# A change to a kernel

A Trainium2 kernel in raw Bass for eight cores. Each change is traced through the code before it is run; then its result is given, and at the end why.

## The inputs

From the reference program:

~~~python
D_MODEL = 1024
BATCH = 1
SEQ = 1024
DEPTH = 2
CHUNK = 64
N_EVEN = (DEPTH + 1) // 2
N_ODD = DEPTH // 2
D_FF = 4 * D_MODEL
RMS_EPS = 1e-6
RET_WIDTH = D_MODEL // 2
RET_HEADS = 4
RET_HEAD_DIM = RET_WIDTH // RET_HEADS
RET_ROPE_BASE = 10000.0
GN_EPS = 1e-5
POOL_WIDTH = D_MODEL - RET_WIDTH
POOL_WINDOWS = (2, 4, 8, 16)
POOL_GROUPS = len(POOL_WINDOWS)
POOL_GROUP_DIM = POOL_WIDTH // POOL_GROUPS
AB_IN_WIDTH = 4 * RET_WIDTH + POOL_WIDTH
AB_OUT_WIDTH = RET_WIDTH + POOL_WIDTH
ATT_HEADS = 16
ATT_HEAD_DIM = D_MODEL // ATT_HEADS
LEFT_CHUNKS = 8
BAND = (LEFT_CHUNKS + 1) * CHUNK
REL_CLIP = 128
N_REL = 2 * REL_CLIP + 1
NEG_INF = -1e30
kernel_name = "hybrid_retention_pool_chunkattn_trunk"
_drawn_inputs = setup_inputs
def setup_inputs(seed: int = 0) -> dict:
    key = jax.random.key(seed)
    ks = jax.random.split(key, 16)
    f32 = jnp.float32
    def nrm(k, shape, scale):
        return jax.random.normal(k, shape, f32) * scale
    return {
        "x": nrm(ks[0], (BATCH, SEQ, D_MODEL), 1.0),
        "mix_norm": 1.0 + nrm(ks[1], (DEPTH, D_MODEL), 0.05),
        "ffn_norm": 1.0 + nrm(ks[2], (DEPTH, D_MODEL), 0.05),
        "w_ffn_in": nrm(ks[3], (DEPTH, D_MODEL, D_FF), D_MODEL ** -0.5),
        "w_ffn_out": nrm(ks[4], (DEPTH, D_FF, D_MODEL), D_FF ** -0.5),
        "ab_w_in": nrm(ks[5], (N_EVEN, D_MODEL, AB_IN_WIDTH), D_MODEL ** -0.5),
        "ab_gn_gain": 1.0 + nrm(ks[6], (N_EVEN, RET_WIDTH), 0.05),
        "ab_w_pool": nrm(ks[7], (N_EVEN, POOL_GROUPS, POOL_GROUP_DIM, POOL_GROUP_DIM), POOL_GROUP_DIM ** -0.5),
        "ab_pool_scale": 1.0 + nrm(ks[8], (N_EVEN, POOL_WIDTH), 0.1),
        "ab_w_out": nrm(ks[9], (N_EVEN, AB_OUT_WIDTH, D_MODEL), AB_OUT_WIDTH ** -0.5),
        "c_w_qkv": nrm(ks[10], (N_ODD, D_MODEL, 3 * D_MODEL), D_MODEL ** -0.5),
        "c_rel_bias": nrm(ks[11], (N_ODD, ATT_HEADS, N_REL), 0.5),
        "c_w_out": nrm(ks[12], (N_ODD, D_MODEL, D_MODEL), D_MODEL ** -0.5),
        "final_norm": 1.0 + nrm(ks[13], (D_MODEL,), 0.05),
    }
def setup_inputs(seed=0):
    import zlib
    import numpy as np
    out = dict(_drawn_inputs(seed))
    spreads = {}
    factors = {'ab_gn_gain': 2.897, 'c_rel_bias': 2.669}
    for name, (base, spread) in spreads.items():
        noise = np.random.default_rng([zlib.crc32(name.encode()), seed]).standard_normal(out[name].shape)
        drawn = base * np.exp(spread * noise) if base else spread * noise
        out[name] = __import__('jax').numpy.asarray(drawn.astype(out[name].dtype))
    for name, factor in factors.items():
        out[name] = (out[name] * factor).astype(out[name].dtype)
    return out
~~~

## The kernel

This version passes the check below. Parts that the changes do not touch are left out, as marked.

~~~python
from contextlib import ExitStack
import concourse.bass as bass
from concourse import mybir
CORES = 8
P = 128
D = 1024
S = 1024
KT = D // P
OWN = S // CORES
CHUNK = 64
BACK = 8 * CHUNK
WIN = BACK + OWN
PRE = S - WIN
WB, PB = WIN // P, PRE // P
HW = WIN // 2
BANK = 512
RET_HEADS = 4
POOL_WINDOWS = (16, 8, 4, 2)
GROUPS = len(POOL_WINDOWS)
HALO = max(POOL_WINDOWS)
EDGE = max(POOL_WINDOWS)
FB = 4
PAIRS = 8
DH = 64
TURNED = ((3, (0, 1)), (5, (2, 3)), (6, (4, 5)), (7, (6,)), (None, (7,)))
TURNED_IN = {g: i for i, (g, _) in enumerate(TURNED)}
OUT1 = [(j, half) for j in range(KT // 2 - 2) for half in (0, 1)] + [
    (j, half) for half in (0, 1) for j in (KT // 2 - 2, KT // 2 - 1)]
RMS_EPS = 1e-6
GN_EPS = 1e-5
MASKED = -1e30
RET_TURN = 5
WARM_UP = 14
KB = PB + WB - 1
U_V0 = 0
U_K0 = U_V0 + KT // 2
U_HEAD = U_K0 + RET_HEADS
# ... lines 38 to 40 left out
U_VQ = U_K1 + 1
# ... lines 42 to 45 left out
N_UNITS = U_BACK1 + KT * FB
RAW, SPARE, IN_X, IN_G, ONCE = 4, 2, 4, 2, 4
U_SPARE, U_IN_X, U_IN_G = U_VQ + 4, U_K1B + 4, U_OUT1 + 6
SLOTS, IN_G_SLOTS, MORE_SLOTS = 3, 2, 4
U_IN_G_SLOTS, U_KEYS_SLOT, U_MORE_SLOTS = U_OUT1 + 2, U_IN1 + 2, U_IN1 + 3
PARTS = ((0, BANK), (BANK, BANK // 2), (BANK + BANK // 2, BANK // 2))
LAST_PARTS = ((0,), (1, 2))
Y_CUT = 384
AHEAD = 5
IN1 = [(j, p) for js in ((0, 1), *((j,) for j in range(2, 2 * FB))) for ps in ((0, 1), (2, 3)) for j in js for p in ps]
IN1_END = [max(n for n, (i, _) in enumerate(IN1) if i == j) for j in range(2 * FB)]
HIDDEN_TURN, HIDDEN_HI = 4, 5
C_K0 = 0
C_HEAD = C_K0 + RET_HEADS
# ... lines 60 to 62 left out
PAIRS_FB = KT // 2
PRODUCTS = 7 * PAIRS_FB
SUMS = ("M5", "M7", "M6", "M3")
MINUS = ("M6", "M7", "M4")
HALF_SLOTS = 2 * SLOTS
EARLY = HALF_SLOTS - 1
def product_order():
    order = []
    for j in range(PAIRS_FB - 1):
        order += [(j, "M1"), (j, "M5"), (j, "M2")] + [(j - 1, "M4")] * (j > 0) + [(j, "M6"), (j, "M3"), (j, "M7")]
    j = PAIRS_FB - 1
    return order + [(j, "M1"), (j, "M5"), (j - 1, "M4"), (j, "M6"), (j, "M2"), (j, "M7"), (j, "M3"), (j, "M4")]
ORDER = product_order()
AT = {jm: x for x, jm in enumerate(ORDER)}
T_ID = 0
T_GN = T_ID + P
T_PS = T_GN + RET_HEADS
T_CNT = T_PS + GROUPS
T_KD = T_CNT + GROUPS * WB * EDGE
T_ALL = T_KD + RET_HEADS * KB
F32 = mybir.dt.float32
F32R = mybir.dt.float32r
ALU = mybir.AluOpType
ACT = mybir.ActivationFunctionType
AX = mybir.AxisListType
class Chain:
    def __init__(self, eng, sem):
        self.eng, self.sem, self.k = eng, sem, 0
    def link(self, ins):
        ins.then_inc(self.sem, 1)
        self.k += 1
        self.eng.wait_ge(self.sem, self.k)
def is_up(u):
    return U_MLP0 <= u < U_K1 and (u - U_MLP0) // KT % 2 == 0
def whole(n):
    return sum(not is_up(u) for u in range(n))
def places(first, more, skip_up=False):
    free, made, taken, products = [(i, None, N_UNITS) for i in range(first)], first, [], []
    for u in range(N_UNITS):
# ... lines 102 to 112 left out
        place, before, times = free.pop(0)
# ... lines 114 to 117 left out
LAND = places(RAW, {U_SPARE: SPARE * [N_UNITS], U_IN_X: IN_X * [N_UNITS], U_IN_G: IN_G * [N_UNITS] + ONCE * [1]})
SPLIT, HALF_SPLIT = places(SLOTS, {U_IN_G_SLOTS: IN_G_SLOTS * [2], U_KEYS_SLOT: [N_UNITS],
                                   U_MORE_SLOTS: MORE_SLOTS * [N_UNITS]}, skip_up=True)
def landing(u):
    return 1 if LAND[u][1] is None else landing(LAND[u][1]) + 1
def halves(x):
    return x.rearrange("p (c n) -> p c n", c=2)
def trunk(nc, weights, x_in, gains_in, small, rot, decay, w_pool, bias_in, gain_in, out):
    with ExitStack() as ctx:
        def sb(name, shape, dt=F32):
            return ctx.enter_context(nc.sbuf_tensor(name, shape, dt))
        def sem(name):
            return ctx.enter_context(nc.semaphore(name))
        def place():
            return (nc.sbuf_base + 31) // 32 * 32
        def alias(name, shape, dt, offset):
            return nc.alloc_sbuf_tensor_at(name, shape, dt, offset=offset)
        x_at = place()
        X = sb("X", [P, KT, WIN])
# ... lines 137 to 145 left out
        R = sb("R", [P, S])
        T = sb("T", [P, T_ALL])
# ... lines 148 to 155 left out
        KD = sb("KD", [P, RET_HEADS * KB])
# ... lines 157 to 162 left out
        M = sb("M", [P, 13952])
        PS = ctx.enter_context(nc.psum_tensor("PS", [P, 8, BANK], F32))
        PSf = PS[:, :, :].rearrange("p b n -> p (b n)")
        def m(at, n):
            return M[:, at:at + n]
        ident = T[:, T_ID:T_ID + P]
        Gp_hi = alias("Gp_hi", [P, KT, PRE], F32R, a_at)
        Gp_lo = alias("Gp_lo", [P, KT, PRE], F32R, a_at + 4 * KT * PRE)
        Xf = X[:, :, :].rearrange("p k n -> p (k n)")
        V0 = [Xf[:, BANK * b:BANK * (b + 1)] for b in range(PB + WB)]
        def a_lo(name, k, n):
            return alias(name, [P, n], F32, a_at + 4 * WIN * (KT + k))
        k_tok = a_lo("k_tok", 3, KB * P)
        kp = alias("kp", [P, PRE], F32, a_at + 4 * (WIN * (KT + 3) + KB * P))[:, :]
        state = [a_lo(f"state{h}", k, WB * P) for h, k in enumerate((5, 2, 6, 7))]
        cos, sin = m(0, S), m(1024, S)
        kT = [m(2048 + WIN * h, WIN) for h in range(RET_HEADS)]
        TR = m(4608, S)
        qT, q_dec, gate, sg, O, sq, probs = (m(5632 + WIN * i, WIN) for i in range(7))
        XP = m(5632, KT * PRE).rearrange("p (k n) -> p k n", k=KT)
        dec = m(10112, RET_HEADS * 2 * P)
        HWIN = HALO + WIN
        tok, summed = m(11136, HWIN), [m(11792, HWIN), TR[:, 0:HWIN]]
        pooled_y = m(12448, WIN)
        SQ = [TR, m(11136, S)]
        T_hi = alias("T_hi", [P, 3, PAIRS_FB, HW], F32R, m_at)
        T_lo = alias("T_lo", [P, 3, PAIRS_FB, HW], F32R, m_at + 4 * 3 * PAIRS_FB * HW)
        c_at = 6 * PAIRS_FB * HW
        c1 = [m(c_at + WIN * i, WIN) for i in (0, 1)]
        c2 = [m(c_at + WIN * (2 + i), WIN) for i in (0, 1)]
        SQ1, SS2 = [m(12160 + WIN * i, WIN) for i in (0, 1)], m(0, WIN)
        scaled = [m(c_at + WIN * (4 + i), WIN) for i in (0, 1)]
        diff, diff_g, b22_g, *t_sum = (m(c_at + WIN * 4 + HW * i, HW) for i in range(6))
        V1 = alias("V1", [P, WB, D], F32, a_at)
        ks_at = a_at + 4 * WB * D
        K_s = [[alias(f"K_s{i}{a}", [P, WIN], F32R, ks_at + 4 * WIN * (2 * i + a)) for a in (0, 1)] for i in (0, 1)]
        K_lo = [alias(f"K_lo{i}", [P, WIN], F32R, ks_at + 4 * WIN * (4 + i)) for i in (0, 1)]
        XT = m(0, D)
        Q_s = [alias(f"Q_s{a}", [P, PAIRS, P], F32R, m_at + 4 * (1024 + D * a)) for a in (0, 1)]
        Q_tok = O_tok = m(3072, D)
        AT_hi = alias("AT_hi", [P, KT, P], F32R, m_at + 4 * 4096)
        AT_lo = alias("AT_lo", [P, KT, P], F32R, m_at + 4 * 5120)
        prob = [m(6144 + WIN * i, WIN) for i in (0, 1)] + [
            alias(f"prob{i}", [P, WIN], F32, ks_at + 4 * WIN * (4 + i))[:, :] for i in (2, 3)]
        PT = [m(7424 + WIN * a, WIN) for a in (0, 1)]
        gain_row = m(8704, D)
        K_in = m(9728, WIN)
        bias = [m(10368 + WIN * i, WIN) for i in range(4)] + [Xf[:, D * IN_X:D * IN_X + WIN]]
        NBIAS = len(bias)
        N_hi = alias("N_hi", [P, KT, P], F32R, m_at + 4 * 1024)
        N_lo = alias("N_lo", [P, KT, P], F32R, m_at + 4 * 2048)
        h_relu = [m(6144 + BANK * i, BANK) for i in (0, 1)]
        h_sq = [m(7168 + BANK * i, BANK) for i in (0, 1)]
        Y = m(10752, D)
        XG = m(11776, D)
        XS = [m(9728 + BANK * i, BANK) for i in (0, 1)]
        H_hi = alias("H_hi", [P, KT * FB, P], F32R, g_at)
        H_lo = alias("H_lo", [P, KT * FB, P], F32R, g_at + 4 * KT * FB * P)
        more = [[alias(f"more{i}{lo}", [P, D], F32R, a_at + 4 * D * at) for lo, at in enumerate(pair)]
                for i, pair in enumerate(((WB, WB + 1), (0, 1), (2, 3), (WB + 2, WB + 3), (4, WB + 4)))]
        in_g_hi = alias("in_g_hi", [P, IN_G_SLOTS, D], F32R, g_at)
        in_g_lo = alias("in_g_lo", [P, IN_G_SLOTS, D], F32R, g_at + 4 * IN_G_SLOTS * D)
        in_g = alias("in_g", [P, ONCE + IN_G, D], F32, g_at + 8 * IN_G_SLOTS * D)
        def landed_at(u):
            n = LAND[u][0]
            if n < RAW:
                return raw[:, n, :]
            n -= RAW
            if n < SPARE:
                return (spare[:, :], m(12928, D))[n]
            n -= SPARE
            if n < IN_X:
                return Xf[:, D * n:D * (n + 1)]
            return in_g[:, (n - IN_X - IN_G) % (IN_G + ONCE), :]
        def raw_quarter(u, second):
            return landed_at(u).rearrange("p (m two c) -> p two m c", two=2, c=P)[:, second]
        def product_w(x, lo):
            at = BANK * (HALF_SPLIT[x][0] % 2)
            return (W_hi, W_lo)[lo][:, HALF_SPLIT[x][0] // 2, at:at + BANK]
        def blocks4(x):
            return x.rearrange("p (m c) -> p m c", c=P)
        def product_raw(fb, j, name):
            u1, u2 = up_units(fb, j)
            if name == "M5":
                return blocks4(sum5[:, :])
            return raw_quarter(u2 if name in ("M7", "M4") else u1, name in ("M2", "M3", "M4"))
        def up_units(fb, j):
            u = U_MLP0 + 2 * KT * fb + 2 * j
            return u, u + 1
        def up_bank(j, of):
            return ((4, 5, 6), (7, 2, 3))[j % 2][of]
        def up_ps(j, of):
            return PS[:, up_bank(j, of), 0:HW]
        def w_part(u, lo):
            n = SPLIT[u][0]
            if n < SLOTS:
                return (W_hi, W_lo)[lo][:, n, :]
            n -= SLOTS
            if n < IN_G_SLOTS:
                return (in_g_hi, in_g_lo)[lo][:, n, :]
            return more[n - IN_G_SLOTS][lo][:, :]
# ... lines 264 to 289 left out
        bias_landed = [sem(f"bias_landed{i}") for i in range(NBIAS)]
        s_done, negm_ready, exp_done, share_ready = sem("s_done"), sem("negm_ready"), sem("exp_done"), sem("share_ready")
        pt_done, pt_ready, o_done, o_ready = sem("pt_done"), sem("pt_ready"), sem("o_done"), sem("o_ready")
        ot_done, at_hi, at_ready = sem("ot_done"), sem("at_hi"), sem("at_ready")
# ... lines 294 to 309 left out
        def pair_of(c):
            return 2 * (c % 2)
        def window_of(c):
            return PS[:, pair_of(c):pair_of(c) + 2, 0:HW]
        def value_bank(half, b):
            return ((2, 3, 4, 0, 1), (5, 2, 3, 4, 0))[half][b]
        V1_UNITS = [(U_VQ + KT * half + 2 * j, half, j) for half in (0, 1) for j in range(KT // 2)]
        def o_ps(n):
            return PS[:, 5, HW:HW + DH] if n % 2 == 0 else PS[:, 7, P:P + DH] if n < 2 * PAIRS - 3 else PS[:, 3, 0:DH]
        def ot_ps(i):
            pairs = TURNED[i][1]
            return PS[:, 4 if i == len(TURNED) - 1 else 2, 0:P * len(pairs)], slice(pairs[0], pairs[-1] + 1)
        def turned_at(k):
            return PS[:, (2, 3, 6, 7)[k % 4], P * (k // 4):P * (k // 4 + 1)]
        PT_PS = PSf[:, 6 * BANK:6 * BANK + WIN]
        @block.sync
        def _(sp):
# ... lines 327 to 349 left out
            for u in range(KT // 2, N_UNITS):
                unit(u)
            for half, cols in enumerate((slice(0, Y_CUT), slice(Y_CUT, D))):
                sp.wait_ge(y_ready[half], 1)
                sp.dma_start(out[:, cols], Y[:, cols]).then_inc(out_landed, 16)
            sp.wait_ge(out_landed, 32)
        @block.gpsimd
# ... lines 357 to 375 left out
        def _(pe):
            def passes(u, hi, lo):
                return (w_part(u, 0), hi), (w_part(u, 0), lo), (w_part(u, 1), hi)
            def col_unit(u, c, hi, lo, first=HALO, width=HW, order=range(KT), ready=None, before={}, prior=False):
                pe.wait_ge(w_lo, whole(u + 1))
                if c < 2:
# ... lines 382 to 398 left out
                last.then_inc(unit_done, 1)
            def row_tile(to, u, kk, hi, lo, start, stop):
                cols = slice(BANK * kk, BANK * (kk + 1))
                for i, (x, w) in enumerate(((hi, 0), (lo, 0), (hi, 1))):
                    last = pe.matmul(to, x, w_part(u, w)[:, cols], start=start and i == 0, stop=stop and i == 2)
                return last
            def spread(at, cols):
                for b in range(cols.shape[1]):
                    last = pe.transpose(PSf[:, at + P * b:at + P * (b + 1)], cols[:, b:b + 1].to_broadcast([P, P]), ident)
                return last
            def norm_sums(v, blocks, bank=6):
                pe.wait_ge(ss_added, KT * (v + 1))
                for b in range(blocks):
                    at = bank * BANK + P * b
                    last = pe.transpose(PSf[:, at:at + P], (SS2 if v == 2 else R)[:, P * b:P * (b + 1)], ident)
                last.then_inc(stat_done, 1)
            def norm_spread(v, blocks, bank=6):
                pe.wait_ge(inv_ready, v + 1)
                spread(bank * BANK, R_tok[:, 0:blocks]).then_inc(spread_done, 1)
            def wide(to, w, x):
                for c in range(0, WIN, BANK):
                    n = min(BANK, WIN - c)
                    last = pe.matmul(PSf[:, to * BANK + c:to * BANK + c + n], w, x[:, c:c + n], start=True, stop=True)
                return last
            def turn_keys(h):
                pe.wait_ge(k_rot, h + 1)
                if h:
                    pe.wait_ge(state_ready, h)
                for b in range(KB):
                    of = kp[:, P * b:P * (b + 1)] if b < PB else kT[h][:, P * (b - PB):P * (b - PB + 1)]
                    last = pe.transpose(PSf[:, 6 * BANK + P * b:6 * BANK + P * (b + 1)], of, ident)
                last.then_inc(k_turned, 1)
            def states(h):
                pe.wait_ge(k_decayed, h + 1)
                for b in range(KB):
                    at = 6 * BANK + P * max(0, b - PB + 1)
                    last = pe.matmul(PSf[:, at:at + P], k_tok[:, P * b:P * (b + 1)], V0[b][:, P * h:P * (h + 1)],
                                     start=(b == 0 or b >= PB), stop=(b >= PB - 1))
                last.then_inc(state_done, 1)
            def retention(h):
                def block(x, b):
                    return x[:, P * b:P * (b + 1)]
# ... lines 441 to 443 left out
                for b in range(WB):
                    last = pe.matmul(PSf[:, 4 * BANK + P * b:4 * BANK + P * (b + 1)], block(kT[h], b), block(qT, b),
                                     start=True, stop=True)
                last.then_inc(score_done, 1)
                pe.wait_ge(q_decayed, h + 1)
# ... lines 449 to 452 left out
                for b in range(WB):
                    pe.matmul(out_ps[b], block(q_dec, b), block(state[h], b), start=(P * b % BANK == 0), stop=False)
                for b in range(WB):
                    pe.wait_ge(p_ready, WB * h + b + 1)
                    pe.matmul(out_ps[b], block(probs, b), V0[PB + b][:, P * h:P * (h + 1)], start=False,
                              stop=(b == WB - 1 or P * (b + 1) % BANK == 0)).then_inc(pv_done, 1)
            def turn_retention(h):
                pe.wait_ge(o_scaled, h + 1)
                for b in range(WB):
                    last = pe.transpose(PSf[:, 4 * BANK + P * b:4 * BANK + P * (b + 1)], O[:, P * b:P * (b + 1)], ident)
                last.then_inc(ret_turned, 1)
            def pool_product(i):
                if i == 0:
                    pe.wait_ge(wp_landed, 16)
                pe.wait_ge(pooled, i + 1)
                wide(6, WP[:, P * i:P * (i + 1)], pooled_y).then_inc(mix_done, 1)
            pe.wait_ge(const_set, 1)
            for _ in range(WARM_UP):
                pe.matmul(PS[:, 7, 0:P], warm[:, :], warm[:, :], start=True, stop=True)
            for j in range(KT // 2):
                u = U_V0 + j
# ... lines 474 to 492 left out
            for h in range(RET_HEADS):
                before = {}
                if h == 0:
                    def norm0():
                        pe.wait_ge(v_read, PB + WB)
                        norm_sums(0, PB + WB)
# ... lines 499 to 501 left out
                if h >= 2:
                    before[2] = lambda h=h: states(h - 2)
                col_unit(U_K0 + h, C_K0 + h, G_hi, G_lo, before=before, prior=True)
            for h in range(RET_HEADS):
                u, c = U_HEAD + 3 * h, C_HEAD + 3 * h
# ... lines 507 to 514 left out
            def mixed(k):
                return (head_ready, k + 1) if k < RET_HEADS else (pool_ready, k - RET_HEADS + 1)
            for n in range(KT):
                col_unit(U_OUT0 + n, C_OUT0 + n, A_hi, A_lo, first=0, order=(0, 1, 2, 4, 5, 6, 3, 7),
                         ready=mixed if n == 0 else None, before={4: lambda: pool_product(GROUPS - 1)} if n == 0 else {})
            t1, t2 = slice(HALO, HALO + HW), slice(HALO + HW, HWIN)
            def product(fb, j, name, bank, start, of, ready=None):
                x = PRODUCTS * fb + AT[j, name]
                pe.wait_ge(up_ready, x + 1)
                for m in range(PAIRS_FB):
                    if ready is not None and fb == 0 and j == 0:
                        pe.wait_ge(ready, m + 1)
                    hi, lo = of(m)
                    for i, (w, b) in enumerate(((0, hi), (0, lo), (1, hi))):
                        last = pe.matmul(up_ps(j, bank), product_w(x, w)[:, P * m:P * (m + 1)], b,
                                         start=start and m == 0 and i == 0, stop=(m == PAIRS_FB - 1 and i == 2),
                                         skip_group_check=True)
                last.then_inc(up_done, 1)
            def left(k):
                return G_hi[:, k, t1], G_lo[:, k, t1]
            def right(k):
                return G_hi[:, k, t2], G_lo[:, k, t2]
            def summed(i, m):
                return T_hi[:, i, m, :], T_lo[:, i, m, :]
            for fb in range(FB):
                for j, name in ORDER:
                    pair = PAIRS_FB * fb + j
                    c = C_MLP0 + KT * fb
                    if name == "M1":
                        if j >= 2:
                            pe.wait_ge(c21_made, pair - 1)
                        product(fb, j, name, 0, True, lambda m: left(2 * m), first_ready)
                    if name == "M5":
                        if j == 1:
                            pe.wait_ge(unit_read, c)
                        if j >= 2:
                            pe.wait_ge(c12_made, pair - 1)
                        product(fb, j, name, 2, True, lambda m: right(2 * m), first_ready)
                    if name == "M2":
                        if j >= 2:
                            pe.wait_ge(q_read, pair - 1)
                        product(fb, j, name, 1, True, lambda m: left(2 * m + 1), b2_ready)
                    if name == "M6":
                        pe.wait_ge(q_kept, pair + 1)
                        product(fb, j, name, 0, False, lambda m: summed(0, m), t2_ready)
                    if name == "M3":
                        pe.wait_ge(r_kept, pair + 1)
                        product(fb, j, name, 2, False, lambda m: right(2 * m + 1))
                    if name == "M7":
                        pe.wait_ge(u_kept, pair + 1)
                        product(fb, j, name, 0, False, lambda m: summed(1, m), t3_ready)
                    if name == "M4":
                        pe.wait_ge(c22_made, pair + 1)
                        product(fb, j, name, 0, False, lambda m: summed(2, m), t4_ready)
                    if fb == 0 and (j, name) == (0, "M7"):
                        norm_sums(1, WB, bank=0)
# ... lines 571 to 583 left out
            def turn_queries(half):
                pe.wait_ge(q1_read, half + 1)
                for g in range(PAIRS // 2):
                    at = BANK * half + P * g
                    last = pe.transpose(PS[:, 6 + half, P * g:P * (g + 1)], Q_tok[:, at:at + P], ident)
                last.then_inc(q1_turned, 1)
            def turn_own(half):
                pe.wait_ge(qs_ready, half + 1)
                for g in range(KT // 2):
                    k = KT // 2 * half + g
                    last = pe.transpose(PS[:, 6 + half, P * g:P * (g + 1)], X[:, k, BACK:WIN], ident)
                last.then_inc(x_turned, 1)
# ... lines 596 to 640 left out
            def out_tile(j, half, kk):
                u, k = U_OUT1 + OUT1.index((j, half)), 2 * j + kk
                pe.wait_ge(w_lo, whole(u + 1))
                pe.wait_ge(at_ready, [i for i, (_, pairs) in enumerate(TURNED) if k in pairs][0] + 1)
                if k == 0:
                    pe.wait_ge(unit_read, C_K1 + PAIRS)
                last = row_tile(PS[:, half, :], u, kk, AT_hi[:, k, :], AT_lo[:, k, :], start=(k == 0), stop=(k == KT - 1))
                if kk:
                    last.then_inc(unit_done, 1)
            def out_unit(j, half):
                out_tile(j, half, 0)
                out_tile(j, half, 1)
            def turn_outputs(i):
                g, pairs = TURNED[i]
                to, _ = ot_ps(i)
                pe.wait_ge(o_ready, 2 * pairs[-1] + 2)
                if g is not None:
                    pe.wait_ge(negm_ready, min(2 * g + 3, 2 * PAIRS))
                for n, k in enumerate(pairs):
                    last = pe.transpose(to[:, P * n:P * (n + 1)], O_tok[:, P * k:P * (k + 1)], ident)
                last.then_inc(ot_done, 1)
            def scores1(g, a):
                n = 2 * g + a
                if a == 0:
                    pe.wait_ge(k1_ready, g + 1)
                    if g == 0:
                        pe.wait_ge(qs_ready, 2)
                        pe.wait_ge(v1_read, 2 * WB)
                if g:
                    pe.wait_ge(negm_ready, n - 1)
                    if a and g >= 2:
                        pe.wait_ge(o_ready, n - 4)
                    elif g - 2 in TURNED_IN:
                        pe.wait_ge(at_ready, TURNED_IN[g - 2] + 1)
                rows = slice(DH * a, DH * (a + 1))
                banks = [(PS[:, 2 + 2 * a + half, 0:HW], slice(HW * half, HW * (half + 1))) for half in (0, 1)]
                for to, cols in banks:
                    pe.matmul(to, Q_s[a][:, g, :], K_s[g % 2][a][:, cols], start=True, stop=False)
                for to, cols in banks:
                    last = pe.matmul(to, Q_s[a][rows, g, :], K_lo[g % 2][rows, cols], start=False, stop=True)
                last.then_inc(s_done, 1)
            def turn_probs(g, a):
                n = 2 * g + a
                pe.wait_ge(exp_done, n + 1)
                if n:
                    pe.wait_ge(pt_ready, n)
                    if a == 0 and g < PAIRS - 1:
                        pe.wait_ge(o_ready, n)
                else:
                    pe.wait_ge(xt_copied, 2)
                for b in range(WB):
                    last = pe.transpose(PT_PS[:, P * b:P * (b + 1)], prob[n % 4][:, P * b:P * (b + 1)], ident)
                last.then_inc(pt_done, 1)
            def attend(g, a):
                n = 2 * g + a
                pe.wait_ge(pt_ready, n + 1)
                if a == 0:
                    pe.wait_ge(negm_ready, min(n + 4, 2 * PAIRS))
                cols = slice(DH * n, DH * (n + 1))
                for b in range(WB):
                    last = pe.matmul(o_ps(n), PT[a][:, P * b:P * (b + 1)], V1[:, b, cols],
                                     start=(b == 0), stop=(b == WB - 1))
                last.then_inc(o_done, 1)
            key_tiles(1, range(0, 4))
            turn_queries(1)
            key_tiles(1, range(4, KT))
            turn_own(1)
# ... lines 708 to 739 left out
            def turn_residual(half):
                pe.wait_ge(xt_added, half + 1)
                for k in range(KT // 2 * half, KT // 2 * (half + 1)):
                    pe.transpose(turned_at(k), XT[:, P * k:P * (k + 1)], ident).then_inc(n_turned, 1)
            def turn_hidden(j):
                pe.wait_ge(h_squared, j + 1)
                if j >= 2:
                    pe.wait_ge(h_ready, j - 1)
                for g in range(4):
                    last = pe.transpose(PS[:, 6 + j % 2, P * g:P * (g + 1)], h_sq[j % 2][:, P * g:P * (g + 1)], ident)
                last.then_inc(h_turned, 1)
# ... lines 751 to 781 left out
        def _(act):
            link = Chain(act, act_step).link
            def slot_free(before):
                if isinstance(before, tuple):
                    act.wait_ge(up_done, before[1] + 1)
                else:
                    act.wait_ge(unit_done, whole(before + 1))
# ... lines 789 to 801 left out
            def split(u):
                if u >= N_UNITS:
                    return
                act.wait_ge(raw_landed[LAND[u][0]], 16 * landing(u))
                before = SPLIT[u][1]
                if before is not None:
                    slot_free(before)
                elif u >= U_MORE_SLOTS:
                    act.wait_ge(o_done, 2 * PAIRS)
                elif u >= U_KEYS_SLOT:
                    act.wait_ge(s_done, 2 * PAIRS)
                elif u >= U_IN_G_SLOTS:
                    act.wait_ge(unit_done, whole(U_OUT1))
                act.copy(w_part(u, 0), landed_at(u)).then_inc(w_hi, 1)
            def square(v, k):
                if k >= 2:
                    act.wait_ge(ss_added, KT * v + k - 1)
                act.activation(SQ1[k % 2], X[:, k, :], ACT.Square).then_inc(sq_ready, 1)
            def norm_root(v, blocks):
                act.wait_ge(ss_ready, v + 1)
                act.activation(sd_tok[:, 0:blocks], ss_tok[:, 0:blocks], ACT.Sqrt, bias=eps[:, 0:1],
                               scale=1.0 / D).then_inc(sd_ready, 1)
            def norm_factor(v, width, bank=6, func=ACT.Copy):
                act.wait_ge(spread_done, v + 1)
                act.activation(R[:, 0:width], PSf[:, bank * BANK:bank * BANK + width], func).then_inc(r_ready, 1)
            def gained(v, k):
                return gains[:, KT * v + k:KT * v + k + 1]
# ... lines 829 to 846 left out
            def decay_keys(h):
                act.wait_ge(k_turned, h + 1)
                if h == 0:
                    act.wait_ge(r_ready, 1)
                else:
                    act.wait_ge(state_done, h)
                for b in range(KB):
                    at = 6 * BANK + P * b
                    last = act.activation(k_tok[:, P * b:P * (b + 1)], PSf[:, at:at + P], ACT.Copy,
                                          scale=KD[:, KB * h + b:KB * h + b + 1])
                last.then_inc(k_decayed, 1)
# ... lines 858 to 867 left out
            def pool_split(i):
                act.wait_ge(mix_done, i + 1)
                act.activation(A_hi[:, RET_HEADS + i, :], PSf[:, 6 * BANK:6 * BANK + WIN], ACT.Copy,
                               scale=T[:, T_PS + i:T_PS + i + 1]).then_inc(pool_hi, 1)
# ... lines 872 to 896 left out
            def ahead(u, n):
                if n >= KT - 2 and u + KT < U_K1:
                    fb = (u + KT - U_MLP0) // (2 * KT)
                    for x in range(2 * (n - KT + 2), 2 * (n - KT + 3)):
                        split_product(PRODUCTS * fb + x)
                else:
                    split(u + n + 2)
# ... lines 904 to 924 left out
            def tile_hi(fb, n):
                pair, c_tile = PAIRS_FB * fb + n // 2, (c1, c2)[n % 2][n // 2 % 2]
                if n % 2 == 0:
                    act.wait_ge(q_read, pair + 1)
                    act.wait_ge(c12_made, pair + 1)
                    link(act.activation(c_tile, c_tile, ACT.Relu))
                else:
                    act.wait_ge(c22_made, pair + 1)
                    act.wait_ge(c21_made, pair + 1)
                    link(act.activation(c_tile[:, HW:WIN], c_tile[:, HW:WIN], ACT.Relu, scale=-1.0))
                link(act.activation(c_tile, c_tile, ACT.Square))
                act.copy(A_hi[:, n, :], c_tile).then_inc(a_hi, 1)
# ... lines 937 to 981 left out
            def copy_queries(half):
                act.wait_ge(q1_turned, half + 1)
                for a in (0, 1):
                    own = slice(DH * a, DH * (a + 1))
                    last = act.copy(Q_s[a][own, 4 * half:4 * half + 4, :].rearrange("p g n -> p (g n)"),
                                    PS[own, 6 + half, :])
                last.then_inc(qs_hi, 1)
            def copy_own(half):
                act.wait_ge(x_turned, half + 1)
                act.copy(XT[:, BANK * half:BANK * (half + 1)], PS[:, 6 + half, :]).then_inc(xt_copied, 1)
            def keys_hi(g):
                act.wait_ge(unit_read, C_K1 + g + 1)
                if g >= 2:
                    act.wait_ge(s_done, 2 * g - 2)
                for a in (0, 1):
                    own = slice(DH * a, DH * (a + 1))
                    last = act.copy(K_s[g % 2][a][own, :], K_in[own, :])
                last.then_inc(k1_hi, 1)
# ... lines 1000 to 1017 left out
            def exp(n):
                act.wait_ge(negm_ready, n + 1)
                act.activation(prob[n % 4], prob[n % 4], ACT.Exp, scale=-1.0, bias=row[:, n:n + 1],
                               accum_out=row[:, 16 + n:17 + n]).then_inc(exp_done, 1)
            def copy_probs(n):
                act.wait_ge(pt_done, n + 1)
                act.copy(PT[n % 2], PT_PS).then_inc(pt_ready, 1)
            def outputs_hi(i):
                of, k = ot_ps(i)
                act.wait_ge(ot_done, i + 1)
                act.copy(AT_hi[:, k, :].rearrange("p g n -> p (g n)"), of).then_inc(at_hi, 1)
# ... lines 1029 to 1064 left out
            def last_square(i):
                first, n = PARTS[i]
                act.wait_ge(xt_added, 3 + i)
                act.activation(Y[:, first:first + n], XT[:, first:first + n], ACT.Square,
                               accum_out=fin[:, i:i + 1]).then_inc(xt_sq, 1)
            def residual_square(half):
                act.wait_ge(xt_added, half + 1)
                act.activation(XS[half], XT[:, BANK * half:BANK * (half + 1)], ACT.Square,
                               accum_out=stat[:, half:half + 1]).then_inc(xt_sq, 1)
# ... lines 1074 to 1081 left out
            def hidden_hi(j):
                act.wait_ge(h_turned, j + 1)
                act.wait_ge(w_lo, whole(U_IN_G + IN_G + ONCE))
                act.wait_ge(unit_done, whole(U_IN_G_SLOTS + 2 * IN_G_SLOTS + SLOTS))
                act.copy(H_hi[:, 4 * j:4 * j + 4, :].rearrange("p g n -> p (g n)"), PS[:, 6 + j % 2, :]).then_inc(h_hi, 1)
            def hidden_square(j):
                act.wait_ge(unit_done, whole(U_IN1 + IN1_END[j] + 1))
                if j >= 2:
                    act.wait_ge(h_turned, j - 1)
                act.activation(h_relu[j % 2], PS[:, 4 + j % 2, :], ACT.Relu).then_inc(h_relued, 1)
                act.wait_ge(h_relued, j + 1)
                act.activation(h_sq[j % 2], h_relu[j % 2], ACT.Square).then_inc(h_squared, 1)
# ... lines 1094 to 1113 left out
        def _(dve):
            link = Chain(dve, dve_step).link
            def split(u):
                if u >= N_UNITS:
                    return
                dve.wait_ge(w_hi, whole(u + 1) - 1)
                dve.tensor_tensor(w_part(u, 1), landed_at(u), w_part(u, 0).bitcast(F32), ALU.subtract).then_inc(w_lo, 1)
            def low(to, of, gain, hi):
                return dve.scalar_tensor_tensor(out=to, in0=of, scalar=gain, in1=hi.bitcast(F32), op0=ALU.mult,
                                                op1=ALU.subtract)
            def gained(v, k):
                return gains[:, KT * v + k:KT * v + k + 1]
            def add_squares(v, k, width):
                of, total = (SQ1 if v else SQ)[k % 2][:, 0:width], (SS2 if v == 2 else R)[:, 0:width]
                dve.wait_ge(sq_ready, KT * v + k + 1)
                if k == 0:
                    dve.tensor_copy(total, of).then_inc(ss_added, 1)
                else:
                    dve.wait_ge(ss_added, KT * v + k)
                    dve.tensor_tensor(total, total, of, ALU.add).then_inc(ss_added, 1)
            def token_sums(v, blocks, bank=6):
                dve.wait_ge(stat_done, v + 1)
                dve.tensor_reduce(ss_tok[:, 0:blocks], PSf[:, bank * BANK:bank * BANK + P * blocks].rearrange(
                    "p (b n) -> p b n", b=blocks), AX.X, ALU.add).then_inc(ss_ready, 1)
            def inverse_root(v, blocks):
                token_sums(v, blocks)
                dve.wait_ge(sd_ready, v + 1)
                dve.reciprocal(R_tok[:, 0:blocks], sd_tok[:, 0:blocks]).then_inc(inv_ready, 1)
                dve.wait_ge(r_ready, v + 1)
# ... lines 1143 to 1145 left out
            def split_first(half, landed, ready):
                cols = slice(BANK * half, BANK * (half + 1))
                dve.wait_ge(landed, 16)
                link(dve.tensor_copy(w_part(0, 0)[:, cols], landed_at(0)[:, cols]))
                dve.tensor_tensor(w_part(0, 1)[:, cols], landed_at(0)[:, cols], w_part(0, 0)[:, cols].bitcast(F32),
                                  ALU.subtract).then_inc(ready, 1)
            split_first(0, first_landed, first_lo)
# ... lines 1153 to 1167 left out
            def by_head(x):
                return x.rearrange("p (h n) -> p h n", h=RET_HEADS)
# ... lines 1170 to 1190 left out
            link(dve.tensor_tensor(sin, sin, R[:, :], ALU.mult))
            win, pre = slice(PRE, S), slice(0, PRE)
            def rotate_keys(h):
                c = C_K0 + h
# ... lines 1195 to 1200 left out
                dve.tensor_tensor(kp, ps_pre, cos[:, pre], ALU.mult)
                for to, of in ((slice(0, 64), slice(64, P)), (slice(64, P), slice(0, 64))):
                    dve.tensor_tensor(TR[to, pre], ps_pre[of], sin[to, pre], ALU.mult)
                    last = dve.tensor_tensor(halves(TR[to, win]), ps[of], halves(sin[to, win]), ALU.mult)
                last.then_inc(unit_read, 1)
                dve.wait_ge(unit_read, c + 1)
                dve.tensor_tensor(kp, kp, TR[:, pre], ALU.add)
                dve.tensor_tensor(kT[h], kT[h], TR[:, win], ALU.add).then_inc(k_rot, 1)
            def carry_state(h):
                block_decay = (1.0 - 2.0 ** (-5 - h)) ** P
                dve.wait_ge(state_done, h + 1)
                last = dve.tensor_copy(state[h][:, 0:P], PS[:, 6, 0:P])
                for b in range(1, WB):
                    link(last)
                    last = dve.scalar_tensor_tensor(out=state[h][:, P * b:P * (b + 1)], in0=state[h][:, P * (b - 1):P * b],
                                                    scalar=block_decay, in1=PSf[:, 6 * BANK + P * b:6 * BANK + P * (b + 1)],
                                                    op0=ALU.mult, op1=ALU.add)
                last.then_inc(state_ready, 1)
# ... lines 1219 to 1223 left out
            def blocks(x):
                return x.rearrange("p (b n) -> p b n", b=WB)
            def rotate_query(h):
# ... lines 1227 to 1233 left out
                dve.tensor_tensor(halves(qT), ps, halves(cos[:, win]), ALU.mult)
                for to, of in ((slice(0, 64), slice(64, P)), (slice(64, P), slice(0, 64))):
                    last = dve.tensor_tensor(halves(TR[to, win]), ps[of], halves(sin[to, win]), ALU.mult)
                last.then_inc(unit_read, 1)
                dve.wait_ge(unit_read, c + 1)
# ... lines 1239 to 1244 left out
            def pool_low(i):
                dve.wait_ge(pool_hi, i + 1)
                low(A_lo[:, RET_HEADS + i, :], PSf[:, 6 * BANK:6 * BANK + WIN], T[:, T_PS + i:T_PS + i + 1],
                    A_hi[:, RET_HEADS + i, :]).then_inc(pool_ready, 1)
# ... lines 1249 to 1268 left out
                def edges(x):
                    return x.rearrange("p (b n) -> p b n", b=WB)[:, :, 0:EDGE]
# ... lines 1271 to 1275 left out
            for h in range(RET_HEADS):
# ... lines 1277 to 1291 left out
                for b in range(WB):
                    cols = slice(P * b, P * (b + 1))
                    dve.scalar_tensor_tensor(out=probs[:, cols], in0=PSf[:, 4 * BANK + P * b:4 * BANK + P * (b + 1)],
                                             scalar=R_tok[:, PB + b:PB + b + 1], in1=dec[:, 2 * P * h:P * (2 * h + 1)],
                                             op0=ALU.mult, op1=ALU.mult).then_inc(p_ready, 1)
# ... lines 1297 to 1313 left out
            def split_product(x):
# ... lines 1315 to 1317 left out
                def of(name):
                    return product_raw(fb, j, name)
                def put_sum(to, a, b):
                    dve.tensor_tensor(of(to), a, b, ALU.add).then_inc(up_sum, 1)
                if name == "M1":
                    for u in up_units(fb, j):
# ... lines 1324 to 1339 left out
            def ahead(u, n):
                if n >= KT - 2 and u + KT < U_K1:
                    fb = (u + KT - U_MLP0) // (2 * KT)
                    for x in range(2 * (n - KT + 2), 2 * (n - KT + 3)):
                        split_product(PRODUCTS * fb + x)
                else:
                    split(u + n + 2)
# ... lines 1347 to 1388 left out
            def tile_lo(fb, n):
                dve.wait_ge(a_hi, KT * fb + n + 1)
                dve.tensor_tensor(A_lo[:, n, :], (c1, c2)[n % 2][n // 2 % 2], A_hi[:, n, :].bitcast(F32),
                                  ALU.subtract).then_inc(a_ready, 1)
# ... lines 1393 to 1425 left out
                u, c = U_MLP0 + 2 * KT * fb + KT, C_MLP0 + KT * fb
                for k in range(KT):
                    ahead(u, k)
                    if fb == 0 and k == 0:
                        dve.wait_ge(r_ready, 2)
                    dve.wait_ge(unit_done, whole(u + k + 1))
                    dve.tensor_tensor(halves(scaled[k % 2]), window_of(c + k), halves(R[:, 0:WIN]),
                                      ALU.mult).then_inc(unit_read, 1)
                    dve.wait_ge(unit_read, c + k + 1)
                    last = dve.tensor_tensor(X[:, k, :], X[:, k, :], scaled[k % 2], ALU.add)
                    if fb == FB - 1:
                        last.then_inc(x_made, 1)
                        dve.wait_ge(x_made, k + 1)
                        dve.wait_ge(g_hi, KT + k + 1)
                        low(G_lo[:, k, HALO:HWIN], X[:, k, :], gained(2, k), G_hi[:, k, HALO:HWIN]).then_inc(g_ready, 1)
                        add_squares(2, k, WIN)
            def keys_in(g):
                dve.wait_ge(unit_done, whole((U_K1 if g == 0 else U_K1B + g - 1) + 1))
                if g:
                    dve.wait_ge(k1_ready, g)
                dve.tensor_tensor(halves(K_in), PS[:, 0:2, 0:HW], halves(R[:, 0:WIN]), ALU.mult).then_inc(unit_read, 1)
            def keys_split(g):
                dve.wait_ge(k1_hi, g + 1)
                dve.wait_ge(unit_read, C_K1 + g + 1)
                for a in (0, 1):
                    own, other = slice(DH * a, DH * (a + 1)), slice(DH * (1 - a), DH * (2 - a))
                    dve.tensor_copy(K_s[g % 2][a][other, :], K_in[own, :])
                for a in (0, 1):
                    own = slice(DH * a, DH * (a + 1))
                    last = dve.tensor_tensor(K_lo[g % 2][own, :], K_in[own, :], K_s[g % 2][a][own, :].bitcast(F32),
                                             ALU.subtract)
                last.then_inc(k1_ready, 1)
            def queries_lo(half):
                dve.wait_ge(qs_hi, half + 1)
                for a in (0, 1):
                    own, other = slice(DH * a, DH * (a + 1)), slice(DH * (1 - a), DH * (2 - a))
                    pairs = slice(4 * half, 4 * half + 4)
                    last = dve.tensor_tensor(Q_s[a][other, pairs, :].rearrange("p g n -> p (g n)"), PS[own, 6 + half, :],
                                             Q_s[a][own, pairs, :].rearrange("p g n -> p (g n)").bitcast(F32), ALU.subtract)
                last.then_inc(qs_ready, 1)
            split(U_K1 + 2)
            inverse_root(2, WB)
            keys_in(0)
            for u, half, j in V1_UNITS:
                split(u + 2)
                if j == 0 and half == 0:
                    keys_split(0)
                split(u + 3)
                if half == 1 and j == 1:
                    queries_lo(0)
                if j == KT // 2 - 1:
                    dve.wait_ge(unit_done, whole(u + 2))
                    dve.tensor_scalar(Q_tok[:, BANK * half:BANK * (half + 1)], PS[:, 6 + half, :], R_tok[:, WB - 1:WB],
                                      DH ** -0.5, ALU.mult, ALU.mult).then_inc(q1_read, 1)
            def biased(n):
                a = n % 2
                dve.wait_ge(s_done, n + 1)
                dve.wait_ge(bias_landed[n % NBIAS], 16 * (n // NBIAS) + 16)
                dve.tensor_tensor_reduce(halves(prob[n % 4]), PS[:, 2 + 2 * a:4 + 2 * a, 0:HW], halves(bias[n % NBIAS]), -1.0,
                                         3.0e38, ALU.add, ALU.min, row[:, n:n + 1]).then_inc(negm_ready, 1)
            def output(n):
                dve.wait_ge(o_done, n + 1)
                dve.wait_ge(share_ready, n // 2 + 1)
                dve.tensor_scalar(O_tok[:, DH * n:DH * (n + 1)], o_ps(n), row[:, 32 + n:33 + n], None,
                                  ALU.mult).then_inc(o_ready, 1)
            def share(g):
                dve.wait_ge(exp_done, 2 * g + 2)
                dve.reciprocal(row[:, 32 + 2 * g:34 + 2 * g], row[:, 16 + 2 * g:18 + 2 * g]).then_inc(share_ready, 1)
            def outputs_lo(i):
                of, k = ot_ps(i)
                dve.wait_ge(at_hi, i + 1)
                dve.tensor_tensor(AT_lo[:, k, :].rearrange("p g n -> p (g n)"), of,
                                  AT_hi[:, k, :].rearrange("p g n -> p (g n)").bitcast(F32),
                                  ALU.subtract).then_inc(at_ready, 1)
            split(U_K1B + 2)
            queries_lo(1)
            keys_in(1)
            keys_split(1)
            split(U_K1B + 3)
            biased(0)
            biased(1)
            keys_in(2)
            for g in range(PAIRS):
                for n in (2 * g + 2, 2 * g + 3):
                    if n < 2 * PAIRS:
                        if n >= 4:
                            dve.wait_ge(pt_done, n - 3)
                        biased(n)
                share(g)
                if g + 2 < PAIRS:
                    keys_split(g + 2)
                if g + 3 < PAIRS:
                    split(U_K1B + g + 4)
                if g + 1 == PAIRS:
                    split(U_IN1 - 1)
                if g in TURNED_IN:
                    outputs_lo(TURNED_IN[g])
                if g + 2 == PAIRS:
                    split(U_OUT1 + 4)
                output(2 * g)
                if g + 3 < PAIRS:
                    keys_in(g + 3)
                else:
                    split(U_OUT1 + {5: 2, 6: 5, 7: 8}[g])
                output(2 * g + 1)
                if PAIRS - 3 <= g < PAIRS - 1:
                    split(U_OUT1 + {5: 3, 6: 6}[g])
            outputs_lo(len(TURNED) - 1)
            def residual(half):
                cols = slice(BANK * half, BANK * (half + 1))
                dve.wait_ge(unit_done, whole(U_OUT1 + OUT1.index((KT // 2 - 1, half)) + 1))
                dve.tensor_tensor(XT[:, cols], XT[:, cols], PS[:, half, :], ALU.add).then_inc(xt_added, 1)
            def residual_last(half):
                dve.wait_ge(unit_done, whole(U_BACK1 + KT * FB // 2 * (half + 1)))
# ... lines 1540 to 1562 left out
            def hidden_lo(j):
                dve.wait_ge(h_hi, j + 1)
                dve.tensor_tensor(H_lo[:, 4 * j:4 * j + 4, :].rearrange("p g n -> p (g n)"), PS[:, 6 + j % 2, :],
                                  H_hi[:, 4 * j:4 * j + 4, :].rearrange("p g n -> p (g n)").bitcast(F32),
                                  ALU.subtract).then_inc(h_ready, 1)
# ... lines 1568 to 1587 left out
def _col(w):
    return list(w.reshape(KT, P, -1, P).transpose(2, 1, 0, 3).reshape(-1, P, D))
def _rows(w, half):
    return list(w[:, BANK * half:BANK * (half + 1)].reshape(-1, 2, P, BANK).transpose(0, 2, 1, 3).reshape(-1, P, D))
def _shape_tables():
    import numpy as np
    f = np.float32
    log_g = np.log1p(-np.exp2(-5.0 - np.arange(RET_HEADS)))
    p, c = np.arange(P)[:, None], np.arange(P)[None, :]
    within = np.exp(np.abs(c - p)[None] * log_g[:, None, None])
    within = np.where(c // CHUNK < p // CHUNK, 0.0, within) * P ** -0.5
    from_start = np.exp(np.broadcast_to(c, (P, P))[None] * log_g[:, None, None])
    decay = np.concatenate([within, from_start], axis=2).transpose(1, 0, 2)
    end = np.array([PRE - P * t for t in range(PB)] + [P] * (WB - 1))
    key_decay = np.exp((end[None, None, :] - p[:, :, None]) * log_g[None, :, None]) * P ** -0.5
    return decay.reshape(P, -1).astype(f), key_decay.reshape(P, RET_HEADS * KB).astype(f)
# ... lines 1604 to 1616 left out
def kernel(x, mix_norm, ffn_norm, w_ffn_in, w_ffn_out, ab_w_in, ab_gn_gain, ab_w_pool, ab_pool_scale, ab_w_out,
# ... lines 1618 to 1629 left out
    def part(i, n):
        return w_in[:, i * ret + n * P:i * ret + (n + 1) * P]
# ... lines 1632 to 1638 left out
    for fb in range(FB):
        cols = slice(fb * D, (fb + 1) * D)
        units += _col(w_ffn_in[0][:, cols]) + _col(w_ffn_out[0][cols])
    keys = _col(w_qkv[:, D:2 * D])
    units += keys[:1]
# ... lines 1644 to 1671 left out
    for core in range(CORES):
        rot, cnt, seen = _core_tables(core)
        small = np.concatenate(
            [np.eye(P, dtype=np.float32)]
            + [ab_gn_gain[0].reshape(RET_HEADS, P).T, ab_pool_scale[0].reshape(GROUPS, P)[groups].T, cnt, key_decay],
            axis=1)
        own = {
            "x_in": padded[OWN * core:OWN * core + S].T.reshape(KT, P, S),
            "small": small,
            "rot": rot,
            "bias_in": np.where(seen[None], banded, np.float32(MASKED)),
        }
        maps.append({**shared, **{name: np.ascontiguousarray(a) for name, a in own.items()}})
    nc = bacc.Bacc("TRN2", target_bir_lowering=False, num_devices=CORES)
    names = ("weights", "x_in", "gains_in", "small", "rot", "decay", "w_pool", "bias_in", "gain_in")
    args = [nc.dram_tensor(name, maps[0][name].shape, F32, kind="ExternalInput").ap() for name in names]
    out = nc.dram_tensor("out", (OWN, D), F32, kind="ExternalOutput").ap()
# ... lines 1689 to 1692 left out
~~~

## The check

Each version is built for the chip and then run in the instruction-level simulator with its race detector on. The run must end, and the outputs must be finite and agree with the reference within bounds. A version can fail by a data race, a semaphore race, a deadlock, NaN or inf, wrong values, a read of memory that it has not written, or a refusal by the build. The simulator fills memory that was never written with NaN and refuses most reads of bytes that still belong to an earlier tile. The race detector takes semaphore waits and drains, with what follows from them, as order. Queue order serves between TensorE's matmuls and transposes, except in the row-tile case below; on another engine it does not order a compute instruction's write after an earlier compute instruction's read, whatever the distance. It also counts as data races, when nothing orders them, two engines on one PSUM bank and 32-partition quadrant, reads included; two matmuls from different row tiles of one tiling mode into one bank and quadrant; and two Pool instructions in which different Q7 cores both read or both write the same 16 partitions, the cores being counted from each operand's start partition. A wait on an engine's compute instruction covers its earlier compute instructions. Most reads of SBUF or PSUM bytes last written under another tensor's name are refused, padding included.

## Change 1, to the kernel above

~~~diff
--- before.py
+++ after.py
@@ -196,7 +196,7 @@
         V1 = alias("V1", [P, WB, D], F32, a_at)
         ks_at = a_at + 4 * WB * D
         K_s = [[alias(f"K_s{i}{a}", [P, WIN], F32R, ks_at + 4 * WIN * (2 * i + a)) for a in (0, 1)] for i in (0, 1)]
-        K_lo = [alias(f"K_lo{i}", [P, WIN], F32R, ks_at + 4 * WIN * (4 + i)) for i in (0, 1)]
+        K_lo = [alias(f"K_lo{a}", [P, WIN], F32R, ks_at + 4 * WIN * (4 + a)) for a in (0, 1)]
         XT = m(0, D)
         Q_s = [alias(f"Q_s{a}", [P, PAIRS, P], F32R, m_at + 4 * (1024 + D * a)) for a in (0, 1)]
         Q_tok = O_tok = m(3072, D)
@@ -672,12 +672,11 @@
                         pe.wait_ge(o_ready, n - 4)
                     elif g - 2 in TURNED_IN:
                         pe.wait_ge(at_ready, TURNED_IN[g - 2] + 1)
-                rows = slice(DH * a, DH * (a + 1))
                 banks = [(PS[:, 2 + 2 * a + half, 0:HW], slice(HW * half, HW * (half + 1))) for half in (0, 1)]
                 for to, cols in banks:
                     pe.matmul(to, Q_s[a][:, g, :], K_s[g % 2][a][:, cols], start=True, stop=False)
                 for to, cols in banks:
-                    last = pe.matmul(to, Q_s[a][rows, g, :], K_lo[g % 2][rows, cols], start=False, stop=True)
+                    last = pe.matmul(to, Q_s[a][:, g, :], K_lo[a][:, cols], start=False, stop=True)
                 last.then_inc(s_done, 1)
             def turn_probs(g, a):
                 n = 2 * g + a
@@ -1450,9 +1449,11 @@
                 for a in (0, 1):
                     own, other = slice(DH * a, DH * (a + 1)), slice(DH * (1 - a), DH * (2 - a))
                     dve.tensor_copy(K_s[g % 2][a][other, :], K_in[own, :])
+                if g:
+                    dve.wait_ge(s_done, 2 * g)
                 for a in (0, 1):
                     own = slice(DH * a, DH * (a + 1))
-                    last = dve.tensor_tensor(K_lo[g % 2][own, :], K_in[own, :], K_s[g % 2][a][own, :].bitcast(F32),
+                    last = dve.tensor_tensor(K_lo[a][own, :], K_in[own, :], K_s[g % 2][a][own, :].bitcast(F32),
                                              ALU.subtract)
                 last.then_inc(k1_ready, 1)
             def queries_lo(half):
@@ -1466,6 +1467,8 @@
             split(U_K1 + 2)
             inverse_root(2, WB)
             keys_in(0)
+            for a in (0, 1):
+                dve.memset(K_lo[a][DH * (1 - a):DH * (2 - a), :].bitcast(F32), 0.0)
             for u, half, j in V1_UNITS:
                 split(u + 2)
                 if j == 0 and half == 0:
@@ -1500,10 +1503,10 @@
             split(U_K1B + 2)
             queries_lo(1)
             keys_in(1)
-            keys_split(1)
             split(U_K1B + 3)
             biased(0)
             biased(1)
+            keys_split(1)
             keys_in(2)
             for g in range(PAIRS):
                 for n in (2 * g + 2, 2 * g + 3):
~~~

### Trace

1. Hunks in order.
 - Alias hunk: `K_lo` keeps the names `K_lo0`/`K_lo1` and their offsets. The index now means head `a`, not `g % 2`.
 - `scores1`: the second matmul reads all 128 rows of `Q_s[a]` and `K_lo[a]`. `rows` is gone.
 - `keys_split`: adds `dve.wait_ge(s_done, 2 * g)` for g > 0 and writes `K_lo[a][own, :]`.
 - After `keys_in(0)`: two memsets of 64 rows of `K_lo[a]` through `.bitcast(F32)`.
 - `keys_split(1)` moves from before `split(U_K1B + 3)` to after `biased(1)`.

2. Is the full-row product the same value? For a=0, rows 0:64 of `Q_s[0]` come from `copy_queries` (high part). Rows 64:128 come from `queries_lo` (low part). `K_lo[0]` holds low keys in rows 0:64 and zeros in 64:128, since the memset slice is `DH * (1 - a):DH * (2 - a)` = 64:128. For a=1 the slice is 0:64 and own is 64:128. The extra terms are finite times 0. The sum stays hi·hi + lo·hi + hi·lo.

3. Is every byte read written first, under that name? The memset covers all 640 columns of the other half, and `keys_split(0)` covers all of own. Both go through `K_lo{a}`. `scores1(0, 0)` waits `k1_ready` 1, incremented by the last subtraction of `keys_split(0)`. The memsets precede it on the Vector queue, and a wait on an engine's compute instruction covers its earlier compute instructions. Written before read.

4. What lived there before? WIN=640, WB=5. `ks_at` is word 5120 of the A region, so `K_lo0` takes words 7680–8319 and `K_lo1` 8320–8959, inside A_lo. The last readers are the back units on TensorE. `keys_in(0)` waits `unit_done` for `whole(U_K1 + 1)`, which follows them all, and the Trainium skill (TensorE page) has matmuls complete in program order. The memsets come after that wait. At the same time ACT may run `keys_hi(0)`, but that writes `K_s` at words 5120–7679. V1 is words 0–5119. Disjoint.

5. Do later users wipe the zeros? `keys_split` writes own rows only. `prob2`/`prob3` start at word 8960. `more[0]` is words 5120–7167, guarded by `s_done` 16. `more[3]` is words 7168–9215 and does overlap, but its first use is guarded by `act.wait_ge(o_done, 2 * PAIRS)`, after the last score. The zeros last through g=7.

6. `K_lo[a]` is now single-buffered over g. Can a rewrite meet a read? `keys_split(g)` overwrites what `scores1(g-1, 0)` and `scores1(g-1, 1)` read; the latter is n=2g-1 and brings `s_done` to 2g. For g=1 the wait is 2, for g=4 it is 8, for g=7 it is 14. Each matches and stands ahead of the subtraction. The `K_s` copies precede the new wait, but they follow `k1_hi`, whose ACT producer waited `s_done` 2g-2; that slot was last read by g-2. Ordered.

7. Can the new wait form a cycle? `keys_split(1)` needs `s_done` 2. `scores1(0, *)` needs `k1_ready` 1, `qs_ready` 2 (from `queries_lo(1)`, issued earlier) and `v1_read` 10. None needs `k1_ready` 2. `biased(1)` just before already waited `s_done` 2. In loop trip g, `keys_split(g + 2)` waits 2g+4, which `biased(2g + 3)` already waited for: trip 0 gives 4, trip 3 gives 10, trip 5 gives 14. `scores1(g+1)` needs `k1_ready` g+2, given by the previous trip.

8. The move also passes `K_in`. `keys_in(2)` waits `k1_ready` 2, and `keys_split(1)` still precedes it. `biased(0)` and `biased(1)`, which now stand ahead of `keys_split(1)`, touch `prob`, `bias` and `row`, not `K_in`. `keys_hi(1)` waits `unit_read` from `keys_in(1)`, unmoved. The TensorE and ACT call orders (708–739, 1029–1064) are left out; the printed waits on `k1_ready` are only those in `scores1` and `keys_in`.

9. PSUM: the second pass goes to the same banks 2+2a and 3+2a with `start=False`. Its operands now start at partition 0 for both heads, so the row-64 tile disappears. Contraction is 128 on both sides and width is 320. Legal.

10. Memset legality: 64 partitions starting at 64 or 0, on SBUF, as fp32. Zero is exact in any rounding. A write through `.bitcast(F32)` later read as F32R might meet a builder check on rounded operands; the Trainium skill does not say, and no printed line refuses it. This remains the residual doubt.

11. Weighing: no fault follows from the printed lines. The riskiest access is the overwrite of single-buffered `K_lo[a]`, closed by `dve.wait_ge(s_done, 2 * g)`. The forecast is a pass, with a build refusal over the bitcast memset as the main alternative.

Verdict before the run: it passes the check (chance of passing: 80 in 100).

### Result

The version passed the check. It also gave the right result on a Trainium2 chip.

## Why change 1 passed

A near version read memory that it had not written, or went out of bounds:

~~~text
RuntimeError: Attempt to read data for sbuf tensor K_lo0_64 (id: 45) accessed memory that's potentially conflicting with
  - K_none0_66 (line 134, 
~~~

From that version to this one:

~~~diff
--- before.py
+++ after.py
@@ -198,5 +198,4 @@
         K_s = [[alias(f"K_s{i}{a}", [P, WIN], F32R, ks_at + 4 * WIN * (2 * i + a)) for a in (0, 1)] for i in (0, 1)]
         K_lo = [alias(f"K_lo{a}", [P, WIN], F32R, ks_at + 4 * WIN * (4 + a)) for a in (0, 1)]
-        K_none = [alias(f"K_none{a}", [P, WIN], F32, ks_at + 4 * WIN * (4 + a)) for a in (0, 1)]
         XT = m(0, D)
         Q_s = [alias(f"Q_s{a}", [P, PAIRS, P], F32R, m_at + 4 * (1024 + D * a)) for a in (0, 1)]
@@ -1470,5 +1469,5 @@
             keys_in(0)
             for a in (0, 1):
-                dve.memset(K_none[a][DH * (1 - a):DH * (2 - a), :], 0.0)
+                dve.memset(K_lo[a][DH * (1 - a):DH * (2 - a), :].bitcast(F32), 0.0)
             for u, half, j in V1_UNITS:
                 split(u + 2)
~~~

The full-row second pass now reads 64 rows per head that the old row slice never touched. For head 0 these are rows 64:128 of `K_lo[0]`, and for head 1 rows 0:64 of `K_lo[1]`. `keys_split` never writes them. What keeps them right is `dve.memset(K_lo[a][DH * (1 - a):DH * (2 - a), :].bitcast(F32), 0.0)`, placed on the Vector queue before `keys_split(0)`, whose `k1_ready` `scores1` waits for.

The near version zeroed the same bytes through a separate alias, `K_none`. Its message names a read of `K_lo0` in conflict with `K_none0`. The rule, from the check, is that most reads of bytes last written under another tensor's name are refused. The bitcast view changes the dtype but keeps the name `K_lo`. The reading matmul is not named; it is likely the low-key pass of `scores1(0, 0)`.

The other risk is that each `K_lo[a]` now serves every pair. Before pair g overwrites it, `dve.wait_ge(s_done, 2 * g)` covers `scores1(g-1, 1)`, which is score number 2g-1. The moved `keys_split(1)` follows `biased(1)`, which already waits for `s_done` 2, so the wait adds no cycle. A version without that wait was not run.

The trace in hindsight. Step 3 decided it: it asked for the writer of every newly read byte "under that name" and found the memset and `keys_split` both going through `K_lo`, the very point on which the near version failed. Step 6 closed the single-buffer overwrite, with waits of 2, 8 and 14 for g = 1, 4 and 7. Step 10 left open whether the builder accepts the fp32 memset of F32R storage; the passing build settles that, and the chip's right result settles it for this use there. Step 8 noted left-out TensorE and ACT call orders; the pass shows that they form no deadlock with the moved `keys_split(1)`.

To carry over. When a matmul is widened to rows that its operand's writers never filled, check that those rows are zeroed before the first read under the same tensor name, and that a buffer no longer alternated waits for the last read of its previous contents.
